# A change to a kernel

A Trainium2 kernel in Tile for eight cores. Each change is traced through the code before it is run; then its result is given, and at the end why.

## The inputs

From the reference program:

~~~python
D_MODEL = 1024
BATCH = 1
SEQ = 512
DEPTH = 2
EPS = 1e-6
D_FF = -(-8 * D_MODEL // (3 * 256)) * 256
POOL_WINDOWS = (2, 4, 8, 16)
POOL_WIDTH = D_MODEL // 2
POOL_GROUP = POOL_WIDTH // len(POOL_WINDOWS)
HGRN_HEADS = 4
HGRN_DK = 128
HGRN_DV = (D_MODEL // 2) // HGRN_HEADS
HGRN_CHUNK = 64
HGRN_KW = HGRN_HEADS * HGRN_DK
HGRN_VW = HGRN_HEADS * HGRN_DV
HYB_IN = POOL_WIDTH + 2 * HGRN_KW + 2 * HGRN_VW
HYB_OUT = POOL_WIDTH + HGRN_VW
DIL_GROUPS = ((128, 1), (512, 4), (2048, 16))
ATT_HEADS_PER_GROUP = 8
ATT_HEAD_DIM = 64
ATT_GROUP_WIDTH = ATT_HEADS_PER_GROUP * ATT_HEAD_DIM
N_ATT_HEADS = len(DIL_GROUPS) * ATT_HEADS_PER_GROUP
ATT_QKV = 3 * len(DIL_GROUPS) * ATT_GROUP_WIDTH
ATT_OUT = ATT_GROUP_WIDTH
REL_BUCKETS = 32
REL_MAX_DIST = 2048
N_HYB = (DEPTH + 1) // 2
N_ATT = DEPTH // 2
kernel_name = 'hybrid_pool_hgrn2_dilated_attn_trunk'
_drawn_inputs = setup_float32
def setup_float32(seed: int = 0) -> dict:
    key = jax.random.key(0)
    ks = jax.random.split(key, 17)
    def nrm(k, shape, scale):
        return jax.random.normal(k, shape, jnp.float32) * scale
    D = D_MODEL
    return {
        'x': nrm(ks[0], (BATCH, SEQ, D), 1.0),
        'c': nrm(ks[1], (BATCH, D), 1.0),
        'ada_w': nrm(ks[2], (DEPTH, 2, D, 3 * D), D ** -0.5),
        'ada_b': nrm(ks[3], (DEPTH, 2, 3 * D), 0.01),
        'norm_pre': 1.0 + nrm(ks[4], (DEPTH, 2, D), 0.1),
        'norm_post': 1.0 + nrm(ks[5], (DEPTH, 2, D), 0.1),
        'ffn_w_in': nrm(ks[6], (DEPTH, D, 2 * D_FF), D ** -0.5),
        'ffn_w_out': nrm(ks[7], (DEPTH, D_FF, D), D_FF ** -0.5),
        'hyb_w_in': nrm(ks[8], (N_HYB, D, HYB_IN), D ** -0.5),
        'hyb_w_out': nrm(ks[9], (N_HYB, HYB_OUT, D), HYB_OUT ** -0.5),
        'pool_w': nrm(ks[10], (N_HYB, len(POOL_WINDOWS), POOL_GROUP, POOL_GROUP), POOL_GROUP ** -0.5),
        'pool_scale': 1.0 + nrm(ks[11], (N_HYB, POOL_WIDTH), 0.1),
        'hgrn_lb_logits': nrm(ks[12], (N_HYB, HGRN_KW), 1.0),
        'hgrn_out_norm': 1.0 + nrm(ks[13], (N_HYB, HGRN_DV), 0.1),
        'att_w_qkv': nrm(ks[14], (N_ATT, D, ATT_QKV), D ** -0.5),
        'att_w_out': nrm(ks[15], (N_ATT, ATT_OUT, D), ATT_OUT ** -0.5),
        'rel_bias': nrm(ks[16], (REL_BUCKETS, N_ATT_HEADS), 0.5),
    }
def setup_float32(seed=0):
    import zlib
    import numpy as np
    out = dict(_drawn_inputs(seed))
    spreads = {}
    factors = {}
    for name, (base, spread) in spreads.items():
        noise = np.random.default_rng([zlib.crc32(name.encode()), seed]).standard_normal(out[name].shape)
        drawn = base * np.exp(spread * noise) if base else spread * noise
        out[name] = __import__('jax').numpy.asarray(drawn.astype(out[name].dtype))
    for name, factor in factors.items():
        out[name] = (out[name] * factor).astype(out[name].dtype)
    return out
def setup_inputs():
    return {k: jnp.asarray(v).astype(jnp.bfloat16) for k, v in setup_float32(0).items()}
~~~

## The kernel

This version passes the check below. Parts that the changes do not touch are left out, as marked.

~~~python
import math
import ml_dtypes
import numpy as np
import concourse.bass as bass
from concourse import mybir
BF = mybir.dt.bfloat16
F32 = mybir.dt.float32
I32 = mybir.dt.int32
U16 = mybir.dt.uint16
AF = mybir.ActivationFunctionType
ALU = mybir.AluOpType
AX = mybir.AxisListType
CORES = ("core_a", "core_b", "hbm")
GROUPS = [list(range(8))]
EPS = 1e-6
NEG = -1e30
POOL_WINDOWS = (2, 4, 8, 16)
def input_shard_spec():
    return {
        "ada_w": (None, None, None, CORES),
        "ada_b": (None, None, CORES),
        "ffn_w_out": (None, CORES, None),
        "pool_w": (None, ("core_a", "core_b"), "hbm", None),
        "pool_scale": (None, ("core_a", "core_b")),
        "hgrn_out_norm": (None, "hbm"),
        "att_w_out": (None, CORES, None),
    }
def _bf(a):
    return np.asarray(a, np.float32).astype(ml_dtypes.bfloat16)
def _tables():
    p = np.arange(128)
    same = (p[:, None] // 64 == p[None, :] // 64) & (p[:, None] % 16 == p[None, :] % 16)
# ... lines 33 to 54 left out
    def bucket(d):
        d = max(d, 0)
        if d < 16:
            return d
        v = np.float32(np.log(np.float32(d) / np.float32(16.0))) / np.float32(math.log(128.0)) * np.float32(16.0)
        return min(16 + int(v), 31)
# ... lines 61 to 68 left out
    onehot = np.zeros((1, 4, 128), np.float32)
# ... lines 70 to 74 left out
def drive(clk, streams, fill):
    live = [[0.0, 0, i, g] for i, g in enumerate(streams)]
    while live:
        ready = [e for e in live if e[0] <= clk.now + 1e-9]
        if not ready:
            t = min(e[0] for e in live)
            fill(t - clk.now)
            clk.now = t
            continue
        e = min(ready, key=lambda e: (e[1], e[2]))
        try:
            cost, delay, rank = next(e[3])
        except StopIteration:
            live.remove(e)
            continue
        clk.now += cost
        e[0], e[1] = clk.now + delay, rank
def kernel(tc, ins, outs):
    nc = tc.nc
    V, S, P, T, SP = nc.vector, nc.scalar, nc.gpsimd, nc.tensor, nc.sync
# ... lines 95 to 99 left out
    with ExitStack() as es:
        cp = es.enter_context(tc.sbuf_pool(name="const", bufs=1))
        wk = es.enter_context(tc.sbuf_pool(name="work", bufs=2))
        mm = es.enter_context(tc.psum_pool(name="mm", bufs=3))
        wm = es.enter_context(tc.psum_pool(name="wm", bufs=1))
        yo = es.enter_context(tc.psum_pool(name="yo", bufs=2))
        ch = es.enter_context(tc.psum_pool(name="ch", bufs=1))
        es.enter_context(tc.manual_schedule())
        def ctile(shape, dt, name):
            return cp.tile(shape, dt, name=name)
        def inl(arr, name, dt, eng):
            t = nc.inline_tensor(arr, name=name)
            s = ctile(list(arr.shape), dt, name + "_sb")
            eng.dma_start(out=s[:], in_=t[:])
            return s
        ccol = ctile([128, 8], BF, "ccol")
        SP.dma_start(out=ccol[:], in_=ins["c"].rearrange("o (p k) -> p (o k)", p=128))
        adaw = [cp.tile([128, 8, 384], BF, name="adaw", bufs=3) for s in range(3)]
        def adaw_src(s):
            return ins["ada_w"][s // 2, s % 2].rearrange("(p k) n -> p k n", p=128)
# ... lines 120 to 133 left out
        P.dma_start(out=gcol[:], in_=ins["norm_pre"][0, 0].rearrange("(c p) -> p c", p=128))
        onehot = inl(_bf(onehot_n), "onehotc", BF, P)
        selq = inl(_bf(onehot_n[0]), "selqc", BF, P)
        grow = wk.tile([4, 8, 256], BF, name="mall", bufs=1)
        for i, nm in enumerate(("norm_pre", "norm_post")):
            P.dma_start(out=grow[:, i * 4 : i * 4 + 4, :], in_=ins[nm].rearrange("l s (q n) -> q (l s) n", q=4))
        adab = ctile([1, 4, 384], BF, "adab")
        P.dma_start(out=adab[:], in_=ins["ada_b"].rearrange("l s n -> (l s n)").unsqueeze(0).rearrange("o (v n) -> o v n", v=4))
        pw = ctile([64, 128], BF, "pw")
        P.dma_start(out=pw[:], in_=ins["pool_w"][0, 0])
# ... lines 144 to 152 left out
        wcat = ctile([128, 1024], BF, "wcat")
        wpo = ctile([128, 1024], BF, "wpo")
        win = [ctile([128, 8, 704], BF, f"win{l}") for l in range(2)]
        wout = [ctile([128, 3, 1024], BF, f"wout{l}") for l in range(2)]
        anti = ctile([128, 128], BF, "anti")
        oht = ctile([35, 2, 640], BF, "oht")
        relm = ctile([35, 3], BF, "relm")
        wqk = ctile([128, 8, 576], BF, "wqk")
        wao = ctile([64, 1024], BF, "wao")
        m16t = nc.inline_tensor(m16_n, name="m16c")
# ... lines 163 to 169 left out
        def ld(key, dst, src, us):
            loads.append((key, dst, src, us))
        def hy(a, n, off):
            return hyw[:, :, a : a + n], hv[:, :, bass.ds(off, n)]
        SP.dma_start(out=hyw[:, :, 0:128], in_=hv[:, :, bass.ds(hd * 128 + 512, 128)])
        SP.dma_start(out=hyw[:, :, 128:256], in_=hv[:, :, bass.ds(hd * 128 + 1024, 128)])
# ... lines 176 to 180 left out
        ld("ptab", ptab[:], plt[bass.ds(hd, 1)].rearrange("o p n -> p (o n)"), 0.3)
        ld("wpo", wpo[:], who[bass.ds(hd * 128, 128), :], 0.8)
        ld("wpo", wcat[64:128, :], who[bass.ds(pid * 64 + 512, 64), :], 0.4)
        def ld_ada(s):
            if s == 3:
                adaw.append(None)
            for k in (0, 4):
                ld(f"adaw{s}", lambda k=k: adaw[s][:, k : k + 4, :], adaw_src(s)[:, k : k + 4, :], 1.2)
        def ld_ffn(l):
            v = ins["ffn_w_in"][l].rearrange("(c p) n -> p c n", p=128)
            for c in range(0, 8, 4):
                ld(f"win{l}", win[l][:, c : c + 4, 0:352], v[:, c : c + 4, bass.ds(pid * 352, 352)], 1.1)
                ld(f"win{l}", win[l][:, c : c + 4, 352:704], v[:, c : c + 4, bass.ds(pid * 352 + 2816, 352)], 1.1)
            wo = ins["ffn_w_out"][l]
            for c in range(2):
                ld(f"wout{l}", wout[l][:, c, :], wo[c * 128 : (c + 1) * 128, :], 0.8)
            ld(f"wout{l}", wout[l][0:96, 2, :], wo[256:352, :], 0.6)
        ld_ada(1)
        ld_ffn(0)
# ... lines 200 to 206 left out
        for t in range(9):
            ld("wqk", wqk[:, :, t * 64 : (t + 1) * 64], av[:, :, t, bass.ds(pid * 64, 64)], 0.73)
        ld("wao", wao[:], ins["att_w_out"][0], 0.4)
        ld_ffn(1)
        flags = set()
        def loader():
            left, total = {}, clk.now
            for l in loads:
                left[l[0]] = left.get(l[0], 0) + 1
            yield 0.0, 0.0, 3
            for i, (key, dst, src, us) in enumerate(loads):
                if key == "bias" and "late" not in flags:
                    flags.add("late")
                    yield 0.0, 14.0, 3
                if callable(dst):
                    if key == "adaw3" and adaw[3] is None:
                        while "rows0" not in flags:
                            yield 0.0, 0.3, 3
                        adaw[3] = cp.tile([128, 8, 384], BF, name="adaw", bufs=3)
                    dst = dst()
                if i == 0 or "late" in flags:
                    corner = dst
                    while len(corner.shape) > 2:
                        corner = corner[:, 0]
                    V.memset(corner[0:1, 0:1], 0.0)
                SP.dma_start(out=dst, in_=src)
                left[key] -= 1
                total += us
                if left[key] == 0:
                    loaded[key] = (clk.now if "late" in flags else total) + us + 1.0
                    if key == "hyw":
                        flags.add(key)
                yield (0.06, us * 1.35, 3) if "late" in flags else (0.0, 0.0, -1)
        mhalf = ctile([128, 2], F32, "mhalf")
        V.memset(mhalf[:], -0.5)
        def rpow(dst, src, n):
            P.tensor_tensor(dst, src, mhalf[:, 0:n], op=ALU.pow)
        warm_ps = wm.tile([128, 256], F32, name="warm")
        warm_in = ctile([128, 256], BF, "warm_in")
        V.memset(warm_in[:], 0.0)
        def warm(n):
            for _ in range(n):
                T.matmul(warm_ps[:], warm_in[:, 0:128], warm_in[:])
        cth = ctile([128, 8], F32, "cth")
        S.activation(cth[:], ccol[:], AF.Tanh, scale=0.5)
        csl = ctile([128, 8], BF, "csl")
        chf = ctile([128, 8], F32, "chf")
        V.tensor_scalar(chf[:], ccol[:], 0.5, None, op0=ALU.mult)
        V.scalar_tensor_tensor(csl[:], cth[:], 1.0, chf[:], op0=ALU.add, op1=ALU.mult)
        ones1 = ctile([1, 1], BF, "ones1")
        V.memset(ones1[:], 1.0)
        AA, GG, SHX, XE = {}, {}, {}, {}
        def exchange(stream, dst, make, **pat):
            print("XCH", stream, round(clk.now,2))
            with tc.collective(replica_groups=GROUPS, shared_outs=[dst], sems=1, stream=stream) as cc:
                src = make()
                inc = cc.remote_dma_broadcast_einops(dst, src, remote_sem=cc.sems[0], **pat)
                cc.wait_inc(cc.sems[0], inc, acquire=[dst])
        callc = ctile([128, 8, 3], BF, "callc")
        def col_mods():
            pc = mm.tile([128, 512], F32, name="mmt")
            for k in range(8):
                for j in range(3):
                    T.matmul(pc[:, j : j + 1], adaw[0][:, k, j * 128 : (j + 1) * 128], csl[:, k : k + 1], start=(k == 0 and j == 0), stop=(k == 7), skip_group_check=True)
            mc = ctile([128, 3], BF, "mc")
            V.tensor_tensor(mc[:], pc[:, 0:3], abc[:], op=ALU.add)
            return mc[:]
        def x_stats(h):
            sq = wk.tile([128, 256], F32, name="sqs")
            ss = wk.tile([128, 3], F32, name="ss")
            S.activation(sq[:], xs[h][:], AF.Square, accum_out=ss[:, 0:1])
            return ss
        pts = {}
        def first_norm(h, ss):
            st = mm.tile([128, 512], F32, name="mmt")
            T.matmul(st[:, 0:1], sel[:], ss[:, 0:1])
            xe = wk.tile([128, 1], F32, name=f"xe{h}")
            V.tensor_scalar(xe[:], st[:, 0:1], EPS, None, op0=ALU.add)
            r2 = wk.tile([128, 1], F32, name="r2")
            rpow(r2[:], xe[:], 1)
            XE[h] = xe
            hh = wk.tile([128, 256], BF, name="hh")
            V.tensor_scalar(hh[:], xs[h][:], r2[:], None, op0=ALU.mult)
            pt = ch.tile([128, 2, 128], BF, name=f"ch{h}")
# ... lines 291 to 293 left out
        def gathered(h, s, make):
            ag = wk.tile([128, 8, 256], BF, name=f"ag{h}", bufs=1)
            exchange(f"s{h}", ag[:], make, repeat="R p f -> S p R f")
            v = ag[:].rearrange("p R (j b q t) -> p j q b R t", j=2, b=2, q=4)
            return v
        def first_apply(h, aac, shc):
            def make():
                hs = wk.tile([128, 256], BF, name="hs")
                hv_ = hs[:].rearrange("p (j b q t) -> p j q b t", j=2, b=2, q=4)
                pv = pts[h][:].rearrange("p j (b q t) -> p j q b t", b=2, q=4)
                for c in range(8):
                    q, j = divmod(c, 2)
                    V.tensor_scalar(hv_[:, j, q], pv[:, j, q], aac[:, c : c + 1], shc[:, c : c + 1], op0=ALU.mult, op1=ALU.add)
                return hs[:]
            return gathered(h, 0, make)
        def chunks_of(v):
            return [v[:, c % 2, c // 2] for c in range(8)]
        def contiguous(v):
            hc = wk.tile([128, 4, 2, 2, 8, 16], BF, name="hc", bufs=2)
            for b in range(2):
                for j in range(2):
                    V.tensor_copy(hc[:, :, j, b], v[:, j, :, b])
            return hc[:].rearrange("p q j b R t -> p (q j) b (R t)")
        gains = ctile([128, 8, 256], BF, "gains")
        def mod_rows(subs, rank):
            n = len(subs)
            row = wk.tile([1, n * 384], BF, name="mrow", bufs=1)
            for i, s in enumerate(subs):
                if s > 0:
                    yield from wait_load(f"adaw{s}", rank)
                ps = mm.tile([128, 512], F32, name="mmt")
                for k in range(8):
                    T.matmul(ps[0:1, 0:384], csl[:, k : k + 1], adaw[s][:, k, :], start=(k == 0), stop=(k == 7))
                    if k == 3:
                        yield 0.7, 0.0, rank
                V.tensor_tensor(row[:, i * 384 : (i + 1) * 384], ps[0:1, 0:384], adab[:, s, :], op=ALU.add)
                flags.add(f"rows{s}")
                yield 1.3, 0.5, rank
            allr = wk.tile([1, 8, n * 384], BF, name="mall", bufs=1)
            exchange("m", allr[:], lambda: row[:], repeat="R p f -> S p R f")
            yield 0.0, 2.5, rank
            for i, s in enumerate(subs):
                def vec(off, ln, i=i):
                    res = []
                    while ln > 0:
                        R, o = divmod(off, 384)
                        m = min(ln, 384 - o)
                        res.append((allr[0:1, R, i * 384 + o : i * 384 + o + m], m))
                        off += m
                        ln -= m
                    return res
                pa = mm.tile([128, 512], F32, name="mmt")
                for v, base in ((0, 1024), (1, 2048)):
                    for q in range(4):
                        o = 0
                        for ap, m in vec(base + q * 256, 256):
                            T.matmul(pa[:, v * 256 + o : v * 256 + o + m], onehot[0:1, q, :], ap, start=(q == 0 and o == 0), stop=(q == 3), skip_group_check=True)
                            o += m
                gg = ctile([128, 256], BF, f"GG{s}")
                V.tensor_tensor(gg[:], pa[:, 256:512], gains[:, 4 + s, :], op=ALU.mult)
                GG[s] = gg
                if s == 0:
                    yield 1.0, 0.0, rank
                    continue
                aa = ctile([128, 256], F32, f"AA{s}")
                V.scalar_tensor_tensor(aa[:], pa[:, 0:256], 1.0, gains[:, s, :], op0=ALU.add, op1=ALU.mult)
                yield 1.3, 0.0, rank
                psh = mm.tile([128, 512], F32, name="mmt")
                for c in range(8):
                    (ap, m), = vec(c * 128, 128)
                    T.matmul(psh[:, c : c + 1], ap, ones1[:])
                shx = ctile([128, 2, 2, 4, 16], BF, f"SHX{s}")
                pv = psh[:, 0:8].rearrange("p (q j) -> p j q", j=2)
                for b in range(2):
                    V.tensor_copy(shx[:, :, b, :, :], pv.unsqueeze(3).broadcast_to([128, 2, 4, 16]))
                AA[s], SHX[s] = aa, shx
                yield 0.6, 0.0, rank
        def prep_gains():
            for i in (2, 0, 1, 3):
                ps = mm.tile([128, 512], F32, name="mmt")
                T.matmul(ps[:], selq[:], grow[:, 2 * i : 2 * i + 2, :].rearrange("q s n -> q (s n)"))
                S.copy(gains[:, 2 * i : 2 * i + 2, :].rearrange("p s n -> p (s n)"), ps[:])
                yield 0.3, 0.3, 4
        def prep_wcat():
            pwt = mm.tile([128, 64], BF, name="mmt")
            T.transpose(pwt[:], pw[:], ident[0:64, 0:64])
            pwts = ctile([128, 64], BF, "pwts")
            V.tensor_copy(pwts[:], pwt[:])
            pscf = ctile([128, 1], F32, "pscf")
            V.tensor_copy(pscf[:], psc[:])
            V.tensor_scalar(wpo[:], wpo[:], pscf[:], None, op0=ALU.mult)
            hgf = ctile([128, 1], F32, "hgf")
            V.tensor_scalar(hgf[64:128, :], hgn[64:128, :], 0.5, None, op0=ALU.mult)
            V.tensor_scalar(wcat[64:128, :], wcat[64:128, :], hgf[64:128, :], None, op0=ALU.mult)
            yield 0.3, 0.3, 4
            for n in range(2):
                ps = yo.tile([128, 512], F32, name="yot")
                T.matmul(ps[0:64, :], pwts[:], wpo[:, n * 512 : (n + 1) * 512])
                S.copy(wcat[0:64, n * 512 : (n + 1) * 512], ps[0:64, :])
            flags.add("wcat")
            yield 0.5, 0.0, 4
        def wait_load(key, rank=4):
            while not (key in loaded and clk.now >= loaded[key]):
                yield 0.0, 0.3, rank
            flags.add(key)
        def background():
            yield from mod_rows([0, 1], 0.5)
            yield from wait_load("bias")
            yield from prep_bias()
            yield from mod_rows([2, 3], 4)
        def fold_out():
            yield from wait_load("wpo")
            yield from prep_wcat()
        def chain(h, s, rs):
            yield 0.0, 2.4, 0
            while s not in GG or (s < 3 and s + 1 not in SHX):
                yield 0.0, 0.2, 0
            xcur = xs[h]
            py = ch.tile([128, 264], F32, name=f"ch{h}")
            for r in range(8):
                T.matmul(py[:, 0:256], ident[:], rs[:, r, :], start=(r == 0), stop=(r == 7))
            last = s == 3
            sq = wk.tile([128, 256], F32, name="sqs")
            ss = wk.tile([128, 3], F32, name="ss")
            yg = wk.tile([128, 256], F32, name="yg")
            S.activation(sq[:], py[:, 0:256], AF.Square, accum_out=ss[:, 0:1])
            V.tensor_tensor(yg[:], py[:, 0:256], GG[s][:], op=ALU.mult)
            n = 1
            if not last:
                n = 3
                sq2 = wk.tile([128, 256], F32, name="sqs")
                S.activation(sq2[:], yg[:], AF.Square, accum_out=ss[:, 1:2])
                sq3 = wk.tile([128, 256], F32, name="sqd", bufs=1)
                V.scalar_tensor_tensor(sq3[:], yg[:], 2.0, xcur[:], op0=ALU.mult, op1=ALU.mult, accum_out=ss[:, 2:3])
            yield 1.0, 1.0, 0
            T.matmul(py[:, 256 : 256 + n], sel[:], ss[:, 0:n])
            v1 = wk.tile([128, 1], F32, name="v1")
            V.tensor_scalar(v1[:], py[:, 256:257], EPS, None, op0=ALU.add)
            r1 = wk.tile([128, 1], F32, name="r1")
            rpow(r1[:], v1[:], 1)
            xn = wk.tile([128, 256], BF if last else F32, name=f"x{h}{'f' if last else ''}")
            if last:
                V.scalar_tensor_tensor(xn[:], yg[:], r1[:], xcur[:], op0=ALU.mult, op1=ALU.add)
                return xn
            t1 = wk.tile([128, 1], F32, name="t1")
            V.tensor_scalar(t1[:], py[:, 257:258], r1[:], py[:, 258:259], op0=ALU.mult, op1=ALU.add)
            xe = wk.tile([128, 1], F32, name=f"xe{h}")
            V.scalar_tensor_tensor(xe[:], t1[:], r1[:], XE[h][:], op0=ALU.mult, op1=ALU.add)
            XE[h] = xe
            xg = wk.tile([128, 1], F32, name="xg")
            V.tensor_scalar(xg[:], xe[:], EPS, None, op0=ALU.max)
            r2 = wk.tile([128, 1], F32, name="r2")
            rpow(r2[:], xg[:], 1)
            V.scalar_tensor_tensor(xn[:], yg[:], r1[:], xcur[:], op0=ALU.mult, op1=ALU.add)
            xs[h] = xn
            hh = wk.tile([128, 256], BF, name="hh")
            V.scalar_tensor_tensor(hh[:], xn[:], r2[:], AA[s + 1][:], op0=ALU.mult, op1=ALU.mult)
            yield 0.1, 3.2, 0
            pt = ch.tile([128, 2, 128], BF, name=f"ch{h}")
            def make():
                for j in range(2):
                    T.transpose(pt[:, j, :], hh[:, j * 128 : (j + 1) * 128], ident[:])
                hs = wk.tile([128, 256], BF, name="hs")
                V.tensor_tensor(hs[:], pt[:].rearrange("p j n -> p (j n)"), SHX[s + 1][:].rearrange("p j b q t -> p (j b q t)"), op=ALU.add)
                return hs[:]
            v = gathered(h, s + 1, make)
            yield 0.2, 2.8, 1
            return v
        def scatter(h, units):
            ysb = wk.tile([128, 8, 256], BF, name=f"ysb{h}", bufs=1)
            rs = wk.tile([128, 8, 256], BF, name=f"rs{h}", bufs=1)
            def make():
                units(ysb)
                return ysb[:]
            exchange(f"s{h}", rs[:], make, rearrange="R (S t) b n -> S (b t) R n")
            return rs
        def evac(ysb, ps, b, n, scale=1.0):
            dst = ysb[:, b * 4 + n * 2 : b * 4 + n * 2 + 2, :].rearrange("p a n -> p (a n)")
            if n == 0:
                S.activation(dst, ps, AF.Copy, scale=scale)
            else:
                V.tensor_scalar(dst, ps, scale, None, op0=ALU.mult)
        def ffn(h, l, v):
            while f"wout{l}" not in loaded:
                yield 0.0, 0.2, 1
            hT = chunks_of(v)
            act = wk.tile([128, 3, 256], BF, name=f"act{h}", bufs=1)
            for m in range(3):
                w = 128 if m < 2 else 96
                ps = mm.tile([128, 2, 256], F32, name="mmt")
                for ab in range(2):
                    for c in range(8):
                        o = ab * 352 + m * 128
                        T.matmul(ps[0:w, ab, :], win[l][:, c, o : o + w], hT[c], start=(c == 0), stop=(c == 7))
                    if ab == 0:
                        yield 0.87, 0.0, 1
                th = wk.tile([128, 256], F32, name="fth")
                S.activation(th[0:w, :], ps[0:w, 0, :], AF.Tanh, scale=0.5)
                t2 = wk.tile([128, 256], F32, name="ft2")
                V.scalar_tensor_tensor(t2[0:w, :], th[0:w, :], 1.0, ps[0:w, 0, :], op0=ALU.add, op1=ALU.mult)
                V.tensor_tensor(act[0:w, m, :], t2[0:w, :], ps[0:w, 1, :], op=ALU.mult)
                yield 0.87, 0.0 if m < 2 else 0.8, 1
            def units(ysb):
                for b in range(2):
                    pss = [(yo if b == 0 else mm).tile([128, 512], F32, name="yot" if b == 0 else "mmt") for n in range(2)]
                    for ks in ((0, 1), (2,)):
                        for n in range(2):
                            for k in ks:
                                kw = 128 if k < 2 else 96
                                T.matmul(pss[n][:], act[0:kw, k, b * 128 : (b + 1) * 128], wout[l][0:kw, k, n * 512 : (n + 1) * 512], start=(k == 0), stop=(k == 2))
                    for n in range(2):
                        evac(ysb, pss[n][:], b, n, 0.5)
            return scatter(h, units)
        hst = {}
        def mixer0(h, v):
            hT = chunks_of(v)
            hc = contiguous(v)
            qf = mm.tile([128, 2, 256], F32, name="mmt")
            for m in range(2):
                for c in range(8):
                    T.matmul(qf[:, m, :], hyw[:, c, m * 128 : (m + 1) * 128], hT[c], start=(c == 0), stop=(c == 7))
                    if c == 3 or (c == 7 and m == 0):
                        yield 0.5, 0.0, 1
            th = wk.tile([128, 2, 256], F32, name="hth", bufs=1)
            S.activation(th[:], qf[:], AF.Tanh, scale=0.5)
            QK = ctile([128, 2, 256], BF, f"QK{h}")
            tot = [wk.tile([128, 256 >> i], F32, name=f"htot{i}", bufs=2) for i in range(8)]
            V.tensor_scalar(tot[0][:], th[:, 1, :], 0.5, 0.5, op0=ALU.mult, op1=ALU.add)
            V.scalar_tensor_tensor(QK[:, 0, :], th[:, 0, :], 1.0, qf[:, 0, :], op0=ALU.add, op1=ALU.mult)
            V.tensor_scalar(QK[:, 1, :], th[:, 1, :], -0.25, 0.25, op0=ALU.mult, op1=ALU.add)
            for i in range(7):
                tv = tot[i][:].rearrange("p (n two) -> p n two", two=2)
                P.tensor_tensor(tot[i + 1][:].unsqueeze(2), tv[:, :, 0:1], tv[:, :, 1:2], op=ALU.mult)
            A = wk.tile([128, 2, 128], BF, name=f"hA{h}", bufs=1)
            A01 = wk.tile([128, 128], BF, name=f"hA01{h}", bufs=1)
            vu, gates = [], []
            hst[("vu", h)] = vu
            yield 0.5, 0.0, 1
            while "hyw" not in flags or "m16" not in loaded:
                yield 0.0, 0.2, 1
            for b in range(2):
                ps = mm.tile([128, 512], F32, name="mmt")
                for c in range(8):
                    T.matmul(ps[:, 0:256], hc[:, c, b], hyw[:, c, 256:512], start=(c == 0), stop=(c == 7))
# ... lines 538 to 543 left out
            pd = mm.tile([128, 2, 128], F32, name="mmt")
# ... lines 545 to 549 left out
            yt = wk.tile([128, 2, 128], BF, name="hyt")
            defer = None
            Kf, Qf = QK[:, 1, :], QK[:, 0, :]
            for li, L in enumerate((1, 2, 4, 8, 16, 32, 64, 128)):
                n = 256 // (2 * L)
                nxt = None
                if L <= 16:
                    pl = mm.tile([128, 2, 64], F32, name="mmt")
# ... lines 558 to 560 left out
                    def nxt(pl=pl, li=li, L=L):
                        V.copy_predicated(
                            A[:].rearrange("p b (n two l) -> p (b n) two l", two=2, l=L)[:, :, 1, :],
                            m16[:, li * 128 : (li + 1) * 128].rearrange("p (n l) -> p n l", l=L),
                            pl[:].rearrange("p b (n l) -> p (b n) l", l=L),
                        )
                elif L == 32:
                    pl = mm.tile([128, 2, 128], F32, name="mmt")
                    for u in range(2):
                        s0 = u * 64
                        for b in range(2):
                            T.matmul(pl[s0 : s0 + 32, b, s0 + 32 : s0 + 64], Kf[:, b * 128 + s0 : b * 128 + s0 + 32], Qf[:, b * 128 + s0 + 32 : b * 128 + s0 + 64], skip_group_check=True)
                    for s0 in (0, 64):
                        S.copy(A[s0 : s0 + 32, :, s0 + 32 : s0 + 64], pl[s0 : s0 + 32, :, s0 + 32 : s0 + 64])
                elif L == 64:
                    pl = mm.tile([128, 2, 128], F32, name="mmt")
                    for b in range(2):
                        T.matmul(pl[0:64, b, 64:128], Kf[:, b * 128 : b * 128 + 64], Qf[:, b * 128 + 64 : b * 128 + 128], skip_group_check=True)
                    S.copy(A[0:64, :, 64:128], pl[0:64, :, 64:128])
                else:
                    px = mm.tile([128, 128], F32, name="mmt")
# ... lines 582 to 585 left out
                defer = nxt
                base = QK[:]
                tv = tot[li][:].rearrange("p (n two) -> p two n", two=2)
                if L < 128:
                    ap = bass.AP(tensor=base.tensor, offset=base.offset + L, ap=[base.ap[0], [256 - L, 2], [2 * L, n], [1, L]])
                    V.tensor_tensor(ap, ap, tv.unsqueeze(3).broadcast_to([128, 2, n, L]), op=ALU.mult)
                elif h == 0:
                    V.tensor_scalar(Kf[:, 0:128], Kf[:, 0:128], tot[7][:, 1:2], None, op0=ALU.mult)
                else:
                    V.tensor_scalar(Qf[:, 128:256], Qf[:, 128:256], tot[7][:, 0:1], None, op0=ALU.mult)
                warm(2)
                if li == 4:
                    while "ptab" not in loaded or len(hst[("vu", 0)]) < 2:
                        yield 0.0, 0.2, 1
                    pp = yo.tile([128, 2, 64], F32, name="yot")
                    for b in range(2):
                        first = h == 0 and b == 0
                        prev = None if first else (vu[0] if b == 1 else hst[("vu", 0)][1])
                        k0 = 0 if first else 128
                        T.matmul(pp[:, b, :], ptab[:, k0 : k0 + 128], vu[b][:, 128:192], start=True, stop=first)
                        if prev is not None:
                            T.matmul(pp[:, b, :], ptab[:, 256:384], prev[:, 128:192], start=False, stop=True)
                    S.copy(yt[:, :, 0:64], pp[:])
                yield 0.5, 0.2, 1
            if h == 1:
                while ("K", 0) not in hst:
                    yield 0.0, 0.2, 1
                px = mm.tile([128, 2, 256], F32, name="mmt")
# ... lines 614 to 616 left out
                AX2 = wk.tile([128, 2, 256], BF, name="hAX", bufs=1)
# ... lines 618 to 620 left out
            po = mm.tile([128, 2, 128], F32, name="mmt")
            ss = wk.tile([128, 2], F32, name="hss")
            for b in range(2):
# ... lines 624 to 629 left out
                for i, (a, w) in enumerate(srcs):
                    T.matmul(po[:, b, :], a, w[:, 0:128], start=(i == 0), stop=(i == len(srcs) - 1))
            for b in range(2):
                sq = wk.tile([128, 128], F32, name="hsq")
                S.activation(sq[:], po[:, b, :], AF.Square, accum_out=ss[:, b : b + 1])
            hv1 = wk.tile([128, 2], F32, name="hv1")
            V.tensor_scalar(hv1[:], ss[:], 1.0 / 128.0, EPS, op0=ALU.mult, op1=ALU.add)
            r = wk.tile([128, 2], F32, name="hr")
            rpow(r[:], hv1[:], 2)
            actT = wk.tile([128, 2, 128], BF, name="hactT")
            for b in range(2):
                gth = wk.tile([128, 64], F32, name="gth")
                S.activation(gth[:], vu[b][:, 192:256], AF.Tanh, scale=0.5)
                gt = wk.tile([128, 64], F32, name=f"gate{b}")
                V.scalar_tensor_tensor(gt[:], gth[:], 1.0, vu[b][:, 192:256], op0=ALU.add, op1=ALU.mult)
                gates.append(gt)
            warm(6)
            for b in range(2):
                V.scalar_tensor_tensor(yt[:, b, 64:128], po[:, b, 64:128], r[:, b : b + 1], gates[b][:], op0=ALU.mult, op1=ALU.mult)
            yield 0.5, 2.5, 1
            while "wcat" not in flags:
                yield 0.0, 0.2, 1
            ptp = mm.tile([128, 2, 128], BF, name="mmt")
            for b in range(2):
                T.transpose(ptp[:, b, :], yt[:, b, :], ident[:])
            S.copy(actT[:], ptp[:])
            return out1(h, lambda b: actT[:, b, :], wcat)
        def out1(h, lhs, w):
            def units(ysb):
                for b in range(2):
                    for n in range(2):
                        ps = (yo if b == 0 else mm).tile([128, 512], F32, name="yot" if b == 0 else "mmt")
                        T.matmul(ps[:], lhs(b), w[:, n * 512 : (n + 1) * 512])
                        evac(ysb, ps[:], b, n)
            return scatter(h, units)
        qa = ctile([65, 3, 512], BF, "qa")
        ka = ctile([65, 3, 512], BF, "ka")
        va = [ctile([128, 3, 65], BF, f"va{i}") for i in range(4)]
        TT = ctile([128, 3, 512], BF, "TTb")
        TR = ctile([128, 3, 512], BF, "TRb")
        def prep_bias():
            vd = nc.dram_tensor("vd", [2, 3, 640], BF)
            vr = ctile([3, 2, 640], BF, "vr")
            for o in range(2):
                for a, n in ((0, 512), (512, 128)):
                    ps = mm.tile([128, 512], F32, name="mmt")
                    T.matmul(ps[0:3, 0:n], relm[:], oht[:, o, a : a + n])
                    S.copy(vr[:, o, a : a + n], ps[0:3, 0:n])
                SP.dma_start(out=vd[o], in_=vr[:, o, :])
                yield 0.5, 0.3, 4
            yield 0.0, 3.0, 4
            for o, t in ((0, TT), (1, TR)):
                SP.dma_start(out=t[:], in_=bass.AP(tensor=vd[o].tensor, offset=o * 1920, ap=[[1, 128], [640, 3], [1, 512]]))
            P.memset(ka[64:65, :, :], 1.0)
            for i in range(4):
                P.memset(va[i][:, :, 64:65], 1.0)
            flags.add("bt")
            yield 0.0, 0.0, 4
        def mixer1(h, v):
            while "bt" not in flags or "wao" not in loaded:
                yield 0.0, 0.2, 1
            hT = chunks_of(v)
            hc = contiguous(v)
            t0 = h * 256
            pq = mm.tile([128, 2, 256], F32, name="mmt")
            pk = mm.tile([128, 2, 256], F32, name="mmt")
            for m in range(3):
                ps = pq[:, m, :] if m < 2 else pk[:, 0, :]
                for c in range(8):
                    T.matmul(ps, wqk[:, c, m * 128 : (m + 1) * 128], hT[c], start=(c == 0), stop=(c == 7))
                for idx in (2 * m, 2 * m + 1):
                    hf = idx % 2
                    src = ps[hf * 64 : hf * 64 + 64, :]
                    t, g = divmod(idx, 3)
                    dst = (qa if t == 0 else ka)[0:64, g, t0 : t0 + 256]
                    sc = 0.125 if t == 0 else 1.0
                    if idx % 2 == 0:
                        S.activation(dst, src, AF.Copy, scale=sc)
                    else:
                        V.tensor_scalar(dst, src, sc, None, op0=ALU.mult)
            yield 2.6, 0.0, 1
            for b in range(2):
                ps = mm.tile([128, 512], F32, name="mmt")
                for c in range(8):
                    T.matmul(ps[:, 0:192], hc[:, c, b], wqk[:, c, 384:576], start=(c == 0), stop=(c == 7))
                S.copy(va[h * 2 + b][:, :, 0:64], ps[:, 0:192].rearrange("p (g e) -> p g e", g=3))
                yield 0.7, 0.0, 1
            nms = []
            for bl in range(2):
                b = h * 2 + bl
                m3 = wk.tile([128, 3], F32, name="am3")
                for g in range(3):
                    kb0 = max(0, b - 1) if g == 0 else 0
                    W = 128 * (b + 1 - kb0)
                    ps = mm.tile([128, 512], F32, name="mmt")
                    T.matmul(ps[:, 0:W], anti[:], TR[:, g, 512 - W : 512], start=True, stop=False)
                    T.matmul(ps[:, 0:W], qa[0:64, g, b * 128 : (b + 1) * 128], ka[0:64, g, kb0 * 128 : (b + 1) * 128], start=False, stop=True)
                    V.reduce_max(m3[:, g : g + 1], ps[:, 0:W], axis=AX.X)
                    yield 0.4, 0.0, 1
                nm = wk.tile([128, 1], BF, name="anm")
                V.tensor_reduce(nm[:], m3[:], axis=AX.X, op=ALU.max, negate=True)
                nms.append(nm)
            yield 0.0, 0.8, 1
            pr = mm.tile([1, 2, 128], F32, name="mmt")
# ... lines 734 to 738 left out
            for kb in range(h * 2 + 2):
                for g in range(3):
                    qb = [b for b in range(h * 2, h * 2 + 2) if b >= kb and (g != 0 or b - kb <= 1)]
                    if qb:
                        units.append((kb, g, qb))
            units.sort(key=lambda u: len(u[2]))
            pend = []
            for i in range(0, len(units), 2):
                grp = units[i : i + 2]
                ps = mm.tile([128, 2, 256], F32, name="mmt")
                PT = wk.tile([128, 2, 256], BF, name="aPT", bufs=6)
                for j, (kb, g, qb) in enumerate(grp):
                    w = 128 * len(qb)
                    d0 = (qb[0] - kb) * 128
                    T.matmul(ps[:, j, 0:w], anti[:], TT[:, g, d0 : d0 + w], start=True, stop=False)
                    T.matmul(ps[:, j, 0:w], ka[:, g, kb * 128 : (kb + 1) * 128], qa[:, g, qb[0] * 128 : qb[0] * 128 + w], start=False, stop=True)
                ws = [128 * len(u[2]) for u in grp]
                if len(grp) == 2 and ws[0] == ws[1]:
                    S.activation(PT[:, :, 0 : ws[0]], ps[:, :, 0 : ws[0]], AF.Exp)
                else:
                    for j in range(len(grp)):
                        S.activation(PT[:, j, 0 : ws[j]], ps[:, j, 0 : ws[j]], AF.Exp)
                for j, (kb, g, qb) in enumerate(grp):
                    for bi, b in enumerate(qb):
                        pend.append((b - h * 2, PT[:, j, bi * 128 : (bi + 1) * 128], va[kb][:, g, :]))
                yield 0.5, 0.0 if i + 2 < len(units) else 0.8, 1
            oT = wk.tile([64, 2, 128], BF, name="aoT")
            po = yo.tile([128, 2, 65], F32, name="yot")
            ons = []
            for bl in range(2):
                mine = [p for p in pend if p[0] == bl]
                for i, (_, pt_, v_) in enumerate(mine):
                    T.matmul(po[:, bl, :], pt_, v_, start=(i == 0), stop=(i == len(mine) - 1))
            rl = wk.tile([128, 2], F32, name="arl")
            V.reciprocal(rl[:].unsqueeze(2), po[:, :, 64:65])
            for bl in range(2):
                on = wk.tile([128, 64], BF, name="aon")
# ... lines 776 to 778 left out
            ptp = mm.tile([64, 2, 128], BF, name="mmt")
            for bl in range(2):
                T.transpose(ptp[:, bl, :], ons[bl][:], ident[:])
            S.copy(oT[:], ptp[:])
            return out1(h, lambda b: oT[:, b, :], wao)
        first = {}
        def half(h):
            while h not in first:
                yield 0.0, 0.1, 1
            v = first[h]
            yield 0.0, 2.4, 1
            for s, fn in enumerate((mixer0, lambda h, v: ffn(h, 0, v), mixer1, lambda h, v: ffn(h, 1, v))):
                rs = yield from fn(h, v)
                yield 1.0, 0.0, 0
                v = yield from chain(h, s, rs)
            fo = wk.tile([128, 8, 256], BF, name=f"rs{h}", bufs=1)
            exchange(f"s{h}", fo[:], lambda: v[:], repeat="R (b t) n -> S (R t) b n", sizes=dict(t=16))
            SP.dma_start(
                out=out[0, h * 256 : (h + 1) * 256, :].rearrange("(b p) d -> p b d", b=2),
                in_=fo[:].rearrange("p (b q) n -> p b (q n)", b=2),
            )
# ... lines 800 to 804 left out
        aac = ctile([128, 8], F32, "aac")
        V.scalar_tensor_tensor(aac[:], cm[:, 8:16], 1.0, gcol[:], op0=ALU.add, op1=ALU.mult)
        shc = ctile([128, 8], F32, "shc")
        V.tensor_copy(shc[:], cm[:, 0:8])
        first[0] = first_apply(0, aac, shc)
        first[1] = first_apply(1, aac, shc)
        for _ in prep_gains():
            pass
        drive(clk, [loader(), half(0), half(1), fold_out(), background()], lambda dt: warm(min(12, int(dt * 4.5))))
~~~

## The check

Each version is built for the chip and then run in the instruction-level simulator with its race detector on. The run must end, and the outputs must be finite and agree with the reference within bounds. A version can fail by a data race, a semaphore race, a deadlock, NaN or inf, wrong values, a read of memory that it has not written, or a refusal by the build. The simulator fills memory that was never written with NaN and refuses most reads of bytes that still belong to an earlier tile. Tile gives a tile its slot at its first write; tiles of one tag take their slots in the order in which the code first writes them, while other ready work may be reordered; a deadlock over slots is found when the kernel is built.

## Change 1, to the kernel above

~~~diff
--- before.py
+++ after.py
@@ -315,23 +315,25 @@
                     V.tensor_copy(hc[:, :, j, b], v[:, j, :, b])
             return hc[:].rearrange("p q j b R t -> p (q j) b (R t)")
         gains = ctile([128, 8, 256], BF, "gains")
-        def mod_rows(subs, rank):
-            n = len(subs)
-            row = wk.tile([1, n * 384], BF, name="mrow", bufs=1)
+        def row_product(row, i, s):
+            ps = mm.tile([128, 512], F32, name="mmt")
+            for k in range(8):
+                T.matmul(ps[0:1, 0:384], csl[:, k : k + 1], adaw[s][:, k, :], start=(k == 0), stop=(k == 7))
+                if k in (2, 5):
+                    yield 0.5, 0.0, 1.5
+            V.tensor_tensor(row[:, i * 384 : (i + 1) * 384], ps[0:1, 0:384], adab[:, s, :], op=ALU.add)
+            flags.add(f"rows{s}")
+            yield 0.3, 0.0, 1.5
+        def new_row():
+            return wk.tile([1, 768], BF, name="mrow", bufs=1)
+        def mod_rows(subs, row):
             for i, s in enumerate(subs):
                 if s > 0:
-                    yield from wait_load(f"adaw{s}", rank)
-                ps = mm.tile([128, 512], F32, name="mmt")
-                for k in range(8):
-                    T.matmul(ps[0:1, 0:384], csl[:, k : k + 1], adaw[s][:, k, :], start=(k == 0), stop=(k == 7))
-                    if k == 3:
-                        yield 0.7, 0.0, rank
-                V.tensor_tensor(row[:, i * 384 : (i + 1) * 384], ps[0:1, 0:384], adab[:, s, :], op=ALU.add)
-                flags.add(f"rows{s}")
-                yield 1.3, 0.5, rank
-            allr = wk.tile([1, 8, n * 384], BF, name="mall", bufs=1)
+                    yield from wait_load(f"adaw{s}", 1.5)
+                    yield from row_product(row, i, s)
+            allr = wk.tile([1, 8, 768], BF, name="mall", bufs=1)
             exchange("m", allr[:], lambda: row[:], repeat="R p f -> S p R f")
-            yield 0.0, 2.5, rank
+            yield 0.0, 2.5, 1.5
             for i, s in enumerate(subs):
                 def vec(off, ln, i=i):
                     res = []
@@ -342,22 +344,25 @@
                         off += m
                         ln -= m
                     return res
-                pa = mm.tile([128, 512], F32, name="mmt")
-                for v, base in ((0, 1024), (1, 2048)):
+                def spread(base):
+                    pa = mm.tile([128, 256], F32, name="mmt")
                     for q in range(4):
                         o = 0
                         for ap, m in vec(base + q * 256, 256):
-                            T.matmul(pa[:, v * 256 + o : v * 256 + o + m], onehot[0:1, q, :], ap, start=(q == 0 and o == 0), stop=(q == 3), skip_group_check=True)
+                            T.matmul(pa[:, o : o + m], onehot[0:1, q, :], ap, start=(q == 0 and o == 0), stop=(q == 3), skip_group_check=True)
                             o += m
+                    return pa
+                pa = spread(2048)
                 gg = ctile([128, 256], BF, f"GG{s}")
-                V.tensor_tensor(gg[:], pa[:, 256:512], gains[:, 4 + s, :], op=ALU.mult)
+                V.tensor_tensor(gg[:], pa[:], gains[:, 4 + s, :], op=ALU.mult)
                 GG[s] = gg
+                yield 0.6, 0.0, 1.5
                 if s == 0:
-                    yield 1.0, 0.0, rank
                     continue
+                pa = spread(1024)
                 aa = ctile([128, 256], F32, f"AA{s}")
-                V.scalar_tensor_tensor(aa[:], pa[:, 0:256], 1.0, gains[:, s, :], op0=ALU.add, op1=ALU.mult)
-                yield 1.3, 0.0, rank
+                V.scalar_tensor_tensor(aa[:], pa[:], 1.0, gains[:, s, :], op0=ALU.add, op1=ALU.mult)
+                yield 0.6, 0.0, 1.5
                 psh = mm.tile([128, 512], F32, name="mmt")
                 for c in range(8):
                     (ap, m), = vec(c * 128, 128)
@@ -367,7 +372,7 @@
                 for b in range(2):
                     V.tensor_copy(shx[:, :, b, :, :], pv.unsqueeze(3).broadcast_to([128, 2, 4, 16]))
                 AA[s], SHX[s] = aa, shx
-                yield 0.6, 0.0, rank
+                yield 0.3, 0.0, 1.5
         def prep_gains():
             for i in (2, 0, 1, 3):
                 ps = mm.tile([128, 512], F32, name="mmt")
@@ -385,7 +390,7 @@
             hgf = ctile([128, 1], F32, "hgf")
             V.tensor_scalar(hgf[64:128, :], hgn[64:128, :], 0.5, None, op0=ALU.mult)
             V.tensor_scalar(wcat[64:128, :], wcat[64:128, :], hgf[64:128, :], None, op0=ALU.mult)
-            yield 0.3, 0.3, 4
+            yield 0.3, 0.3, 0.5
             for n in range(2):
                 ps = yo.tile([128, 512], F32, name="yot")
                 T.matmul(ps[0:64, :], pwts[:], wpo[:, n * 512 : (n + 1) * 512])
@@ -397,12 +402,12 @@
                 yield 0.0, 0.3, rank
             flags.add(key)
         def background():
-            yield from mod_rows([0, 1], 0.5)
+            yield from mod_rows([0, 1], row01)
             yield from wait_load("bias")
             yield from prep_bias()
-            yield from mod_rows([2, 3], 4)
+            yield from mod_rows([2, 3], new_row())
         def fold_out():
-            yield from wait_load("wpo")
+            yield from wait_load("wpo", 0.5)
             yield from prep_wcat()
         def chain(h, s, rs):
             yield 0.0, 2.4, 0
@@ -494,15 +499,20 @@
                 V.tensor_tensor(act[0:w, m, :], t2[0:w, :], ps[0:w, 1, :], op=ALU.mult)
                 yield 0.87, 0.0 if m < 2 else 0.8, 1
             def units(ysb):
-                for b in range(2):
-                    pss = [(yo if b == 0 else mm).tile([128, 512], F32, name="yot" if b == 0 else "mmt") for n in range(2)]
-                    for ks in ((0, 1), (2,)):
-                        for n in range(2):
-                            for k in ks:
-                                kw = 128 if k < 2 else 96
-                                T.matmul(pss[n][:], act[0:kw, k, b * 128 : (b + 1) * 128], wout[l][0:kw, k, n * 512 : (n + 1) * 512], start=(k == 0), stop=(k == 2))
+                def piece(ps, b, n, ks):
+                    for k in ks:
+                        kw = 128 if k < 2 else 96
+                        T.matmul(ps[:], act[0:kw, k, b * 128 : (b + 1) * 128], wout[l][0:kw, k, n * 512 : (n + 1) * 512], start=(k == 0), stop=(k == 2))
+                pss = [yo.tile([128, 512], F32, name="yot") for n in range(2)]
+                for ks in ((0, 1), (2,)):
                     for n in range(2):
-                        evac(ysb, pss[n][:], b, n, 0.5)
+                        piece(pss[n], 0, n, ks)
+                for n in range(2):
+                    evac(ysb, pss[n][:], 0, n, 0.5)
+                for n in range(2):
+                    ps = mm.tile([128, 512], F32, name="mmt")
+                    piece(ps, 1, n, (0, 1, 2))
+                    evac(ysb, ps[:], 1, n, 0.5)
             return scatter(h, units)
         hst = {}
         def mixer0(h, v):
@@ -528,6 +538,8 @@
             A01 = wk.tile([128, 128], BF, name=f"hA01{h}", bufs=1)
             vu, gates = [], []
             hst[("vu", h)] = vu
+            if h == 0:
+                warm(8)
             yield 0.5, 0.0, 1
             while "hyw" not in flags or "m16" not in loaded:
                 yield 0.0, 0.2, 1
@@ -593,7 +605,7 @@
                     V.tensor_scalar(Kf[:, 0:128], Kf[:, 0:128], tot[7][:, 1:2], None, op0=ALU.mult)
                 else:
                     V.tensor_scalar(Qf[:, 128:256], Qf[:, 128:256], tot[7][:, 0:1], None, op0=ALU.mult)
-                warm(2)
+                warm(3)
                 if li == 4:
                     while "ptab" not in loaded or len(hst[("vu", 0)]) < 2:
                         yield 0.0, 0.2, 1
@@ -691,12 +703,10 @@
             hT = chunks_of(v)
             hc = contiguous(v)
             t0 = h * 256
-            pq = mm.tile([128, 2, 256], F32, name="mmt")
-            pk = mm.tile([128, 2, 256], F32, name="mmt")
             for m in range(3):
-                ps = pq[:, m, :] if m < 2 else pk[:, 0, :]
+                ps = mm.tile([128, 256], F32, name="mmt")
                 for c in range(8):
-                    T.matmul(ps, wqk[:, c, m * 128 : (m + 1) * 128], hT[c], start=(c == 0), stop=(c == 7))
+                    T.matmul(ps[:], wqk[:, c, m * 128 : (m + 1) * 128], hT[c], start=(c == 0), stop=(c == 7))
                 for idx in (2 * m, 2 * m + 1):
                     hf = idx % 2
                     src = ps[hf * 64 : hf * 64 + 64, :]
@@ -707,7 +717,7 @@
                         S.activation(dst, src, AF.Copy, scale=sc)
                     else:
                         V.tensor_scalar(dst, src, sc, None, op0=ALU.mult)
-            yield 2.6, 0.0, 1
+                yield 0.9, 0.0, 1
             for b in range(2):
                 ps = mm.tile([128, 512], F32, name="mmt")
                 for c in range(8):
@@ -808,6 +818,10 @@
         V.tensor_copy(shc[:], cm[:, 0:8])
         first[0] = first_apply(0, aac, shc)
         first[1] = first_apply(1, aac, shc)
+        row01 = new_row()
+        for _ in row_product(row01, 0, 0):
+            pass
         for _ in prep_gains():
             pass
+        warm(8)
         drive(clk, [loader(), half(0), half(1), fold_out(), background()], lambda dt: warm(min(12, int(dt * 4.5))))
~~~

### Trace

1. Hunks in order.
   - `mod_rows` is split. `row_product` takes an "mmt" bank and yields at k = 2 and 5, and `new_row` takes tag "mrow" (bufs=1, [1,768]). Ranks become 1.5.
   - `pa` becomes two [128,256] tiles from `spread`, with an extra yield between GG and AA.
   - `prep_wcat` and its `wait_load("wpo", 0.5)` move to rank 0.5.
   - `background` passes `row01`, then `new_row()`.
   - ffn `units` takes its b=1 banks one at a time.
   - `mixer0` gets extra `warm` calls (pool wm).
   - `mixer1` replaces `pq`/`pk` with three "mmt" tiles and three yields.
   - The tail computes row 0 before `prep_gains`.

2. Is `row01` fully written before it is sent? The tail runs `row_product(row01, 0, 0)`, which writes columns 0:384. In `mod_rows([0, 1], row01)`, s=0 is skipped by `if s > 0`. s=1 waits for adaw1 and writes 384:768. Only then does `exchange("m", ...)` read `row[:]`, so all 768 columns have a writer. For [2,3], both s pass the test, giving 0:384 and 384:768. `new_row()` is evaluated when `background` reaches that line, after the first exchange has been traced, so the single mrow slot passes on in order.

3. Does tag "mall" (bufs=1) still hand over from `grow` to `allr`? `prep_gains` reads `grow` four times before `drive`, and `allr` is first written inside `drive`. Sizes stay 8·256 and 8·768 elements. The second `allr` comes after every `vec` reader of the first has been traced. Order is kept.

4. Early "rows0": the loader may now create adaw[3] at once, in adaw[0]'s slot. Row 0's matmuls are already traced, and `col_mods` uses adaw[0] for `aac` before them. The SP load waits for T reads whose inputs (`csl`, adaw[0]) need no later load, so there is no cycle. Row 0's add on V sits behind `first_apply`, whose inputs come from the earlier exchange; that also needs nothing from `drive`.

5. `spread(2048)`: q=3 covers offsets 2816 to 3071, and 3072 = 8·384, so it stays in bounds. The start flag falls on q=0, o=0 only. Per the Trainium skill's PSUM page, that clears the bits of the whole bank over the written quadrants, here all 128 partitions. Later q=0 segments then overwrite, and q=1..3 add zeros or their own rows. Each `pa` has its own bank, and V reads it with one SBUF operand. Values are unchanged.

6. The new yield exposes GG[s] before SHX[s]. `chain` waits on `s in GG` and, for s<3, `s + 1 in SHX`. AA[s] and SHX[s] are set together before a yield. Chain 0 uses GG[0], AA[1] and SHX[1], all covered. Chain 3 uses only GG[3].

7. Can "mmt" (three banks) lock up? `row_product` now holds one bank across yields at rank 1.5, so both halves at rank 1 can run in between. A hold that needs later T work is the dangerous kind, because T would be stuck ahead of it.
   - ffn: each half holds one `ps` across the `ab == 0` yield. Two halves plus background is exactly 3, and none asks for a fourth until its own tile ends.
   - ffn `units`, old form: two mmt banks for b=1 beside one other half's and one background hold would have been 4. The new `piece(ps, 1, n, (0, 1, 2))` is evacuated before the next n needs a bank, so 1+1+1 = 3.
   - `qf`: the half yields with delay 0, and its readers follow without a yield. Again 3 in all.

8. Is there a fourth claimant at a rank below 1? `chain` uses tag ch. `prep_wcat` takes `pwt` in mmt at rank 0.5, which could meet two `qf` plus a background row. However, "wpo" is queued before `ld_ada(1)`, whose two 1.2 loads end later, and background holds no bank before adaw1 is loaded. `fold_out` polls every 0.3, so `pwt` is traced before that hold can begin. Its yo pair is evacuated in one step.

9. `mixer0` keeps a deferred `pl` across yields and takes a new one. Holds can reach h0 old, h1 old, background and h0 new: four. Does T wait for ever? For a new step with `L <= 16`, `copy_predicated` on h0's old `pl` needs only that tile's earlier matmuls and `A`/`m16`. Its V predecessors do not depend on the new `pl`. At those steps V therefore frees the bank and T goes on. The lines that call `defer` are left out; for `L <= 16` either placement leaves this true of what is printed, while at `L == 32` an `S.copy` of the new `pl` also writes `A`, so that step is left open.

10. `mixer1`: `ps[:]` is [128,256], the same shape as `pq[:, m, :]` was. `src = ps[hf * 64 : ...]` still indexes 2-D. Both evacuations are traced before each `yield 0.9`, so no bank is held. Could half 1 read ka or va before half 0 writes them? Half 0 wins ties by index, and its QKV and va yields have delay 0. If half 1 polls "bt" first, it does one m and half 0 then passes it.

11. Does a background row meet `mixer1`, whose `anm` tiles share two slots? `chain` for s=1 needs SHX[2], which comes after both `row_product` calls for 2 and 3. No row bank is held by then.

12. Starvation: while `chain` polls with cost 0 and delay 0.2, background at 1.5 is ready and runs, so the clock moves. All generators still yield triples. `row01` is bound before `drive` starts.

13. Banks: mm 3, wm 1, yo 2 and ch0/ch1 2 make 8, as before. `warm` writes a bank that nothing reads, and `warm_in` is memset. SBUF tags keep their sizes.

14. Weighing: the riskiest new access is the row bank held across yields at rank 1.5. It is likely closed by the one-at-a-time `piece` evacuation in ffn and, for `L <= 16`, by V freeing the deferred `pl`. No wrong value, unwritten read or missing wait was found. The residue is slot pressure in `mixer0`'s unseen lines. The forecast is a pass.

Verdict before the run: it passes the check (chance of passing: 77 in 100).

### Result

The version passed the check.

## Why change 1 passed

A near version deadlocked:

~~~text
concourse.bass_interp.DeadlockException: Deadlock detected!
Tile mmt_1066 (needed by I-1069, InstMatmult from kernel.py::508) is waiting for a slot of tag 'mmt' (without tag= or offset=, a tile's tag is its name) of pool 'mm' (bufs=3); all of that tag's slots are held by mmt_1042, mmt_1065, mmt_960.
If the tiles on a line above must be live at the same time, raise bufs= for their tag or give some of them another tag.
Core 0, ins I-1070, InstMatmult from kernel.py::508 deadlocked waiting for instruction I-1069, InstMatmult from kernel.py::508 to start in instruction I-1070
[cut]
~~~

From that version to this one (the hunks that bear on the fault; 2 others are left out):

~~~diff
--- before.py
+++ after.py
@@ -500,13 +500,18 @@
                 yield 0.87, 0.0 if m < 2 else 0.8, 1
             def units(ysb):
-                for b in range(2):
-                    pss = [(yo if b == 0 else mm).tile([128, 512], F32, name="yot" if b == 0 else "mmt") for n in range(2)]
-                    for ks in ((0, 1), (2,)):
-                        for n in range(2):
-                            for k in ks:
-                                kw = 128 if k < 2 else 96
-                                T.matmul(pss[n][:], act[0:kw, k, b * 128 : (b + 1) * 128], wout[l][0:kw, k, n * 512 : (n + 1) * 512], start=(k == 0), stop=(k == 2))
+                def piece(ps, b, n, ks):
+                    for k in ks:
+                        kw = 128 if k < 2 else 96
+                        T.matmul(ps[:], act[0:kw, k, b * 128 : (b + 1) * 128], wout[l][0:kw, k, n * 512 : (n + 1) * 512], start=(k == 0), stop=(k == 2))
+                pss = [yo.tile([128, 512], F32, name="yot") for n in range(2)]
+                for ks in ((0, 1), (2,)):
                     for n in range(2):
-                        evac(ysb, pss[n][:], b, n, 0.5)
+                        piece(pss[n], 0, n, ks)
+                for n in range(2):
+                    evac(ysb, pss[n][:], 0, n, 0.5)
+                for n in range(2):
+                    ps = mm.tile([128, 512], F32, name="mmt")
+                    piece(ps, 1, n, (0, 1, 2))
+                    evac(ysb, ps[:], 1, n, 0.5)
             return scatter(h, units)
         hst = {}
~~~

The easiest place to break is the b=1 output projection in ffn's `units`. `row_product` now keeps an mmt bank over its yields at rank 1.5, so the rank-1 halves run in between. A half also keeps its `ps` over `yield 0.87, 0.0, 1` after `ab == 0`.

In the near version `units` wrote both `pss` tiles of b=1 before any `evac`. The message's needed tile, mmt_1066, is first written by I-1069. Counting from the near diff's hunk header, its line is `T.matmul(pss[n][:], ...)`, so mmt_1065, numbered just before it in the same tag, is the first b=1 tile of the same `pss` list. Its own k=2 matmul is issued after I-1069, so its `evac` cannot run yet. The other holders, mmt_1042 and mmt_960, are likely the other half's `ps` and the background row. If so, their remaining matmuls are issued to the tensor engine behind the blocked one, and no slot is freed.

Here `piece(ps, 1, n, (0, 1, 2))` is followed by `evac(ysb, ps[:], 1, n, 0.5)` before the next tile's first write. The scalar and vector engines can empty the bank, and beside those two holders the demand is 1+1+1 = 3.

The message and the code give bufs=3, and the check's text says that a tile takes its slot at its first write. The kernel before the change had the paired form too. There the row ran at rank 0.5, ahead of the halves, or at rank 4, behind them. The printed lines do not exclude a rank-4 overlap.

On a chip. No chip run of this version is shown, and a pass in the simulator leaves that open.

The trace in hindsight. The forecast was right. Step 7 decided it: it counted the old pair as "would have been 4" and closed it with the one-at-a-time `piece` and `evac`, which is the near version's failure. Step 9 rests on the left-out lines that call `defer`; the pass settles that this build finds no slot cycle in `mixer0`, without showing their order. Step 10's claim that half 0 "then passes it" is partly a guess about timing, and the pass supports it for this schedule only. Step 4 places `col_mods` before the row product although its call is left out. The trace named no second fault.

To carry over. When a stream's PSUM tile is newly held across yields between other streams, count every concurrent holder of that tag and check that no step first-writes two tiles before evacuating one while another holder's remaining work queues behind it on the same engine.
